# A change to a kernel

A Trainium2 kernel in raw Bass. Each change is traced through the code before it is run; then its result is given, and at the end why.

## The inputs

From the reference program:

~~~python
D_MODEL = 2048
BATCH = 1
SEQ = 256
DEPTH = 1
N_META = 16
D_ATTN = D_MODEL // 2
N_HEADS_SB = 16
HEAD_DIM_SB = D_ATTN // N_HEADS_SB
D_POOL = D_MODEL // 4
POOL_WINDOWS = (2, 4, 8, 16)
N_POOL_GROUPS = len(POOL_WINDOWS)
POOL_GROUP_DIM = D_POOL // N_POOL_GROUPS
D_CONV = D_MODEL // 4
CONV_WIDTH = 31
D_MIX = D_ATTN + D_POOL + D_CONV
D_IN_PROJ = 3 * D_ATTN + D_POOL + 2 * D_CONV
D_FF = ((8 * D_MODEL + 3 * 256 - 1) // (3 * 256)) * 256
BLOCK_Q = 128
EPS = 1e-6
kernel_name = "hybrid_stickbreak_pool_conformer_trunk"
_drawn_inputs = setup_inputs
def setup_inputs(seed: int = 0) -> dict:
    key = jax.random.key(seed)
    ks = jax.random.split(key, 20)
    f32 = jnp.float32
    def nrm(k, shape, scale):
        return jax.random.normal(k, shape, f32) * scale
    def gain(k, shape):
        return 1.0 + 0.05 * jax.random.normal(k, shape, f32)
    return {
        "x": nrm(ks[0], (BATCH, SEQ, D_MODEL), 1.0),
        "meta_tokens": nrm(ks[1], (N_META, D_MODEL), 1.0),
        "pre_mix_g": gain(ks[2], (DEPTH, D_MODEL)),
        "w_in": nrm(ks[3], (DEPTH, D_MODEL, D_IN_PROJ), D_MODEL ** -0.5),
        "w_pool": nrm(ks[4], (DEPTH, N_POOL_GROUPS, POOL_GROUP_DIM, POOL_GROUP_DIM), POOL_GROUP_DIM ** -0.5),
        "pool_scale": gain(ks[5], (DEPTH, D_POOL)),
        "w_dw": nrm(ks[6], (DEPTH, CONV_WIDTH, D_CONV), CONV_WIDTH ** -0.5),
        "b_dw": nrm(ks[7], (DEPTH, D_CONV), 0.02),
        "conv_ln_g": gain(ks[8], (DEPTH, D_CONV)),
        "conv_ln_b": nrm(ks[9], (DEPTH, D_CONV), 0.02),
        "w_pw": nrm(ks[10], (DEPTH, D_CONV, D_CONV), D_CONV ** -0.5),
        "mix_out_g": gain(ks[11], (DEPTH, D_MIX)),
        "w_out": nrm(ks[12], (DEPTH, D_MIX, D_MODEL), D_MIX ** -0.5),
        "post_mix_g": gain(ks[13], (DEPTH, D_MODEL)),
        "pre_ffn_g": gain(ks[14], (DEPTH, D_MODEL)),
        "w_gate": nrm(ks[15], (DEPTH, D_MODEL, D_FF), D_MODEL ** -0.5),
        "w_up": nrm(ks[16], (DEPTH, D_MODEL, D_FF), D_MODEL ** -0.5),
        "w_down": nrm(ks[17], (DEPTH, D_FF, D_MODEL), D_FF ** -0.5),
        "post_ffn_g": gain(ks[18], (DEPTH, D_MODEL)),
    }
def setup_inputs(seed=0):
    import zlib
    import numpy as np
    out = dict(_drawn_inputs(seed))
    spreads = {}
    factors = {'pool_scale': 2.684, 'b_dw': 3.513, 'conv_ln_b': 7.02}
    for name, (base, spread) in spreads.items():
        noise = np.random.default_rng([zlib.crc32(name.encode()), seed]).standard_normal(out[name].shape)
        drawn = base * np.exp(spread * noise) if base else spread * noise
        out[name] = __import__('jax').numpy.asarray(drawn.astype(out[name].dtype))
    for name, factor in factors.items():
        out[name] = (out[name] * factor).astype(out[name].dtype)
    return out
~~~

## The kernel

This version passes the check below. Parts that the changes do not touch are left out, as marked.

~~~python
from contextlib import ExitStack
import concourse.bass as bass
from concourse import mybir
F32 = mybir.dt.float32
F32R = mybir.dt.float32r
ALU = mybir.AluOpType
ACT = mybir.ActivationFunctionType
AX = mybir.AxisListType
P = 128
EPS = 1e-6
NEG = -1e30
WSLOTS = 4
CK = 4
BLK = 256
DCOLS = 512
LAG = 3
WARM_LOAD, WARM_SUM, WARM_ROWS, WARM_FFN = 5, 2, 10, 23
def build_trunk(nc, x, meta, pre_mix_g, w_in, w_pool, pool_scale, w_dw, b_dw, conv_ln_g, conv_ln_b, w_pw,
                mix_out_g, w_out, post_mix_g, pre_ffn_g, w_gate, w_up, w_down, post_ffn_g, out):
    _, SEQ, D = x.shape
    META = meta.shape[0]
    TOK = META + SEQ
    NQ = SEQ // P
    KT = D // P
    TAPS, DC = w_dw.shape[1], w_dw.shape[2]
    NPG, PG = w_pool.shape[1], w_pool.shape[2]
    DP = NPG * PG
    DA = D - DP - DC
    DH = 64
    FF = w_gate.shape[2]
    FT = FF // P
# ... lines 32 to 44 left out
    Q_FFN = Q_OUT + NOB * CK
    NFB = FF // BLK
    Q_DOWN = Q_FFN + 2 * CK * NFB
    DN = D // DCOLS
# ... lines 49 to 70 left out
    assert n_taps == len(TAP_ORDER)
    VEC_AT = CK
    HALF, QUART = D // 2, D // 4
    MSEG = P // META
    XBANKS = 6
# ... lines 76 to 78 left out
    PE_LNV = PE_LNM + 4
    PE_PW = PE_LNV + 9
    PE_SSC = PE_PW + 6
    PE_SSA = Q_OUT + 13
    X_AGAIN = Q_OUT + 14
    OUT_K = KT // 2
    SIDE_G = DN_OUT = D // DCOLS
    OUT_G = 2 * DN_OUT
    OC = OUT_K // 2
# ... lines 88 to 94 stand in the diff
    NFG = FF // DCOLS
    NG = NFG + DW
    SEVEN_F, SEVEN_U = (0, 1, 2, 3), (11, 12, 13, 14, 15, 16, 17, 18, 19)
    SUM_AT = {4: 11, 10: 12, 12: 13, 18: 14, 22: 15, 24: 16, 28: 17, 32: 18, 36: 19}
    SUM_NO = {d: i for i, d in enumerate(SUM_AT.values())}
    F_SUM_AT = {10: 0, 12: 1, 13: 2, 14: 3}
    WITH_SPARE, WITH_SLOTS = range(1, 10), range(1, 9)
    ROUND = ["PPPPPPPP"] + ["PZPZPZZP" if g in WITH_SPARE else "PPZPZPZP" for g in range(1, NFG)] + ["PPPPZPPZPPZPPZPZPZPZPP", "PPPZPZPZPZPZPZPZPZPZPP"]
    BEGIN = [Q_FFN + KT * g for g in range(NFG)] + [Q_DOWN + FT * n for n in range(DW)]
    END = Q_DOWN + DW * FT
# ... lines 105 to 108 left out
    TURNS = [in_turn(g) for g in range(NG)]
    SEVENS = [(g, d) for g in range(NG) for d, c in zip(TURNS[g], ROUND[g]) if c == "Z"]
    SEVEN_NO = {gd: z for z, gd in enumerate(SEVENS)}
    SEVENS_TO = [sum(1 for k, _ in SEVENS if k <= g) for g in range(NG)]
    FOLD = [2 * ROUND[g].rindex("Z") + 1 if "Z" in ROUND[g] else -1 for g in range(NG)]
    QUARTERS = [(0, 0), (0, 1), (1, 0), (1, 1)]
    INNER_AT = 5
    FOLDS_F = len(QUARTERS) * (NFG - 1)
    assert DW == 2 and ROUND[NG - 1].endswith("P" * (LAST // 2)) and all(d in SUM_NO for d in SEVEN_U)
    def place_of(q):
        g = max(g for g in range(NG) if BEGIN[g] <= q)
        ch = q - BEGIN[g]
        return g, ch, TURNS[g][ch // 2]
    IN_PRODUCT = {BEGIN[g] + 3: g for g in WITH_SPARE}
    IN_FOLD = {BEGIN[g + 1] + 1: g for g in WITH_SPARE}
# ... lines 124 to 132 left out
    RSLOTS = WSLOTS + 2
# ... lines 134 to 136 left out
    for q in range(Q_FFN, END):
        if q % 2 == 0:
            last_in.update({r: last_in.get(r, -1) for r in range(WSLOTS, RSLOTS)})
            roomy = place_of(q)[0] in WITH_SLOTS
            at = min(range(0, RSLOTS if roomy else WSLOTS, 2), key=lambda r: last_in[r])
# ... lines 142 to 150 left out
    with ExitStack() as ctx:
        top = [(nc.sbuf_base + 63) // 64 * 64]
        def place(nbytes):
            at = top[0]
# ... lines 155 to 158 left out
        CE = CK * BLK
        CST = 640
        raw = sb_at("raw", [P, WSLOTS, CE], F32, place(4 * WSLOTS * CE))
        w_hi = sb_at("w_hi", [P, WSLOTS, CE], F32R, place(4 * WSLOTS * CE))
        w_lo = sb_at("w_lo", [P, WSLOTS, CE], F32R, place(4 * WSLOTS * CE))
# ... lines 164 to 166 left out
        gmix = sb_at("gmix", [P, D], F32, a_in + 4 * (KT * 2 * TOK - D))
        gbc = sb_at("gbc", [P, D], F32, a_in)
        a_acc, a_sums = a_in + 4 * D, a_in + 4 * D + 4 * NQ * WIDE
# ... lines 170 to 175 left out
        ysb = sb_at("ysb", [P, NQ, D], F32, a_xt)
        tx = sb_at("tx", [P, 4, DCOLS], F32, a_xt)
        t_lo = sb_at("t_lo", [P, 4, DCOLS], F32R, a_xt)
        t_hi = sb_at("t_hi", [P, 4, DCOLS], F32R, a_xt + 16 * DCOLS)
        a_inner = top[0] + 4 * KT * SEQ + 4 * CST
        a_spare = a_inner + 4 * 4 * max(WITH_SPARE) * 2 * SEQ
        tx2 = sb_at("tx2", [P, 4, DCOLS], F32, a_spare)
        t_lo2 = sb_at("t_lo2", [P, 4, DCOLS], F32R, a_spare)
        t_hi2 = sb_at("t_hi2", [P, 4, DCOLS], F32R, a_spare + 16 * DCOLS)
        sums_of, hi_of, lo_of = (tx, tx2), (t_hi, t_hi2), (t_lo, t_lo2)
        raw_x = sb_at("raw_x", [P, 2, CE], F32, a_inner + 4 * 4 * max(WITH_SLOTS) * 2 * SEQ)
        def raw_of(q):
            r = raw_at(q)
            return raw[:, r, :] if r < WSLOTS else raw_x[:, r - WSLOTS, :]
# ... lines 190 to 195 stand in the diff
        diag = xs[:, 0, 0:NQ * P].rearrange("p (m t) -> p m t", m=NQ)
        a_y = place(4 * KT * SEQ)
        h2rows = sb_at("h2rows", [P, NQ, D], F32, a_y)
        sums_f = sb_at("sums_f", [P, len(SEVEN_F), 4, 2, P], F32R, a_y)
        gated = [sb_at("gated0", [P, DCOLS], F32, a_in + 4 * KT * 2 * SEQ), sb_at("gated1", [P, DCOLS], F32, a_inner + 4 * FT * 2 * SEQ)]
        assert 4 * DCOLS <= 8 * KT * (TOK - SEQ)
        sums_y = sb_at("sums_y", [P, max(len(SEVEN_U) - IN_U, 1), 3, 2, P], F32R, a_y)
        assert 32 * P * len(SEVEN_F) <= 4 * KT * SEQ and 24 * P * (len(SEVEN_U) - IN_U) <= 4 * KT * SEQ
        side = sb_at("side", [P, KT * SEQ], F32, a_y)
        a_c = place(4 * CST)
        cst = sb_at("cst", [P, CST], F32, a_c)
        cst_r = sb_at("cst_r", [P, CST], F32R, a_c)
        a_ff = place(4 * FT * 2 * SEQ)
        place(4 * DCOLS)
        assert a_inner == a_ff and a_spare + 32 * DCOLS <= a_ff + 4 * FT * 2 * SEQ
        ffn = sb_at("ffn", [P, FT, 2, SEQ], F32R, a_ff)
        AR = (FT - KT) * 2 * SEQ
        arena = sb_at("arena", [P, AR], F32, a_ff + 4 * KT * 2 * SEQ)
        arena_r = sb_at("arena_r", [P, AR], F32R, a_ff + 4 * KT * 2 * SEQ)
        assert top[0] <= nc.sbuf_usable_end
        def carve(tensor, at, *dims):
            n = 1
            for d in dims:
                n *= d
            ap = tensor[:, at:at + n]
            if len(dims) == 2:
                ap = ap.rearrange("p (a b) -> p a b", a=dims[0])
            if len(dims) == 3:
                ap = ap.rearrange("p (a b c) -> p a b c", a=dims[0], b=dims[1])
            return ap, at + n
        ident, c = carve(cst, 0, P)
        ones, c = carve(cst, c, P)
        NV = 3 * KT + PT + 3 * CT
        NB = NV - KT
        vec, c = carve(cst, c, NV)
        dw, c = carve(cst, c, TAPS * CT)
        eps, c = carve(cst, c, 1)
        ss0, c = carve(cst, c, 3)
        ssx, c = carve(cst, c, NQ, 2)
# ... lines 235 to 241 stand in the diff
        ssy, c = carve(cst, c, NQ, DN)
        ssr, c = carve(cst, c, NQ)
        r1, c = carve(cst, c, NQ)
        ssh, c = carve(cst, c, NQ)
        r2c, c = carve(cst, c, NQ)
        assert c <= CST
        V_PRE, V_MIX, V_FFN = 0, KT, 2 * KT
        V_PS, V_BDW = 3 * KT, 3 * KT + PT
# ... lines 250 to 257 left out
        assert c <= KT * SEQ
# ... lines 259 to 262 left out
        xsm = arena[:, c:c + D // MSEG]
# ... lines 264 to 305 left out
        ps = ctx.enter_context(nc.psum_tensor("ps", [P, 8, 512], F32))
        def sem(name):
            return ctx.enter_context(nc.semaphore(name))
        slot_free = sem("slot_free")
        raw_landed = [sem(f"raw_landed{s}") for s in range(RSLOTS)]
        hi_done, lo_done, chunks_used = sem("hi_done"), sem("lo_done"), sem("chunks_used")
        x_landed = [sem(f"x_landed{m}") for m in range(3)]
        grow_landed, vec_landed, sw_landed, gbc_landed, stored = (
            sem("grow_landed"), sem("vec_landed"), sem("sw_landed"), sem("gbc_landed"), sem("stored"))
        const_step, const_ready, pads_ready, pads0, lg_done = (
            sem("const_step"), sem("const_ready"), sem("pads_ready"), sem("pads0"), sem("lg_done"))
        signs_rounded, sp_hi_done, sp_lo_done = sem("signs_rounded"), sem("sp_hi_done"), sem("sp_lo_done")
        ss_dve, ss_act, r0_done, diag_made, xs_act, rows_scaled, half_hi, half_lo = (
            sem(n) for n in ("ss_dve", "ss_act", "r0_done", "diag_made", "xs_act", "rows_scaled", "half_hi", "half_lo"))
        blk_step, ssm_made, meta_turned, meta_kept, meta_done = (
            sem(n) for n in ("blk_step", "ssm_made", "meta_turned", "meta_kept", "meta_done"))
        grow_turned, grow_done, vec_turned, vec_done, u_made, u_hi, u_lo = (
            sem("grow_turned"), sem("grow_done"), sem("vec_turned"), sem("vec_done"), sem("u_made"), sem("u_hi"),
            sem("u_lo"))
        a_kept, gate_sig, glu_done, tap_done = sem("a_kept"), sem("gate_sig"), sem("glu_done"), sem("tap_done")
        pu_kept, pool_step, mix_made, pm_done, ssp_made, rp_done, pn_done, pool_hi, pool_lo = (
            sem("pu_kept"), sem("pool_step"), sem("mix_made"), sem("pm_done"), sem("ssp_made"), sem("rp_done"),
            sem("pn_done"), sem("pool_hi"), sem("pool_lo"))
        lnm_made, ln_cent, ln_sq, lnv_made, ln_r, ln_y, ln_act, pw_made, oc_done, ssc_made, rc_done, cn_done, \
            conv_hi, conv_lo = (sem(n) for n in ("lnm_made", "ln_cent", "ln_sq", "lnv_made", "ln_r", "ln_y", "ln_act",
                                                 "pw_made", "oc_done", "ssc_made", "rc_done", "cn_done",
                                                 "conv_hi", "conv_lo"))
        v_kept, q_kept, k_kept, vt_made, vt_kept = (
            sem("v_kept"), sem("q_kept"), sem("k_kept"), sem("vt_made"), sem("vt_kept"))
        z_made, zm_done, log_step, sp_done, sum_made, lw_done, wt_done, o_made, o_sq, o_hi, o_acc, o_lo = (
            sem(n) for n in ("z_made", "zm_done", "log_step", "sp_done", "sum_made", "lw_done", "wt_done", "o_made",
                             "o_sq", "o_hi", "o_acc", "o_lo"))
        ssa_made, ra_done, part_kept, out_half, y_done, y_sq, yg_done, ssr_done, r1_done = (
            sem(n) for n in ("ssa_made", "ra_done", "part_kept", "out_half", "y_done", "y_sq", "yg_done", "ssr_done",
                             "r1_done"))
        x_again, gmix_landed, tiles_added = sem("x_again"), sem("gmix_landed"), sem("tiles_added")
        rows_done, turned, h2_hi, h2_lo, h2_sq, r2c_done = (
# ... lines 343 to 350 stand in the diff
                                              "h2_kept", "h2_back0", "h2_back1"))
        h2_back = [h2_back0, h2_back1]
        def tiles(w):
            return w.rearrange("a (kt p) n -> p (a kt) n", p=P)
        win_v, wout_v, wg_v, wu_v, wd_v = tiles(w_in), tiles(w_out), tiles(w_gate), tiles(w_up), tiles(w_down)
        out_v = out.rearrange("a (m p) d -> p (a m) d", p=P)
        def acc_of(m, cols):
            n = cols.start // WIDE
            return f_acc[n][:, m, cols.start - n * WIDE:cols.stop - n * WIDE]
        def quarter(g, m, j):
            return ps[:, 4 * (g % 2) + 2 * j + m, :]
# ... lines 362 to 378 left out
        def _(sp_eng):
            sp_eng.dma_start(xr[:, 2, 0:D // MSEG], meta.rearrange("t (s c) -> (t s) c", s=MSEG)).then_inc(x_landed[2], 16)
            for m in range(NQ):
                sp_eng.dma_start(xr[:, m, :], x[0, m * P:(m + 1) * P, :]).then_inc(x_landed[m], 16)
            def load(src, kt, n0, q, slot, kts=CK, cols=BLK, wait=True):
                if wait:
                    sp_eng.wait_ge(lo_done, q - WSLOTS + 1)
                    if not isinstance(q, int):
                        sp_eng.sem_inc(slot_free, 1)
                sp_eng.dma_start(raw[:, slot, :].rearrange("p (k n) -> p k n", k=kts),
                                 src[:, kt:kt + kts, bass.ds(n0, cols)]).then_inc(raw_landed[slot], 16)
            for i in range(2):
                for b, col in enumerate((C_A, C_GATE)):
                    for s in range(CK):
                        q = Q_CONV + (2 * i + b) * CK + s
                        load(win_v, s * CK, col + i * BLK, q, s, wait=q >= WSLOTS)
# ... lines 395 to 401 left out
            for g in range(OUT_G):
                for s in range(OC):
                    q = Q_OUT + g * OC + s
                    load(wout_v, KT0[g < SIDE_G] + 2 * s, g % SIDE_G * DCOLS, q, q % WSLOTS, kts=2, cols=DCOLS)
            for q in range(Q_FFN, END):
                g, ch, d = place_of(q)
                kt = 2 * d + ch % 2
                if q == Q_FFN + 9:
                    sp_eng.wait_ge(rows_done, NQ * DN)
                    for m in range(NQ):
                        sp_eng.dma_start(out_v[:, m, :], h2rows[:, m, :]).then_inc(h2_kept, 16)
                r, p = RAW_AT[q], RAW_BEFORE[q]
                if p < 0:
                    sp_eng.wait_ge(h2_sq, NQ)
                elif p in POOL_NO:
                    sp_eng.wait_ge(lo_pool, POOL_NO[p] + 1)
                else:
                    sp_eng.wait_ge(lo_done, lo_by_dve(p))
                if p >= Q_FFN:
                    before, ch_b, d_b = place_of(p)
                    if (before, d_b) in SEVEN_NO:
                        sp_eng.wait_ge(t_made, 3 * SEVEN_NO[before, d_b] + 3)
                if g < NFG:
                    for j, src in enumerate((wg_v, wu_v)):
                        sp_eng.dma_start(raw_of(q)[:, j * DCOLS:(j + 1) * DCOLS],
                                         src[:, kt, g * DCOLS:(g + 1) * DCOLS]).then_inc(raw_landed[r], 16)
                else:
                    n0 = (g - NFG) * WIDE
                    sp_eng.dma_start(raw_of(q), wd_v[:, kt, n0:n0 + WIDE]).then_inc(raw_landed[r], 16)
            sp_eng.wait_ge(h2_kept, 16 * NQ)
# ... lines 432 to 444 stand in the diff
            pool.memset(ones, 1.0).then_inc(const_step, 1)
            pool.memset(eps, EPS).then_inc(const_step, 1)
            pool.memset(negtri, -1.0).then_inc(const_step, 1)
            pool.memset(negones, -1.0).then_inc(const_step, 1)
            pool.memset(mask, 0.0).then_inc(const_step, 1)
            pool.memset(blk, 1.0).then_inc(blk_step, 1)
            pool.wait_ge(const_step, 6)
            pool.wait_ge(blk_step, 1)
# ... lines 453 to 458 left out
            pool.affine_select(ident, ident, [[-1, P]], ALU.not_equal, 1.0, base=0,
# ... lines 460 to 462 left out
            for at, n, base in ((S0, P - META, META), (S1, P, 0), (S2, TOK - 2 * P, 0)):
                pool.affine_select(mask[:, at:at + n], mask[:, at:at + n], [[1, n]], ALU.is_gt, NEG, base=base,
                                   channel_multiplier=-1).then_inc(const_ready, 1)
            at = 0
            for v in (mix_out_g, pre_ffn_g, pool_scale, b_dw, conv_ln_g, conv_ln_b):
                n = v.shape[1] // P
                pool.dma_start(vrow[at:at + n, :], v.rearrange("a (c p) -> (a c) p", p=P)).then_inc(vec_landed, 16)
                at += n
# ... lines 471 to 494 left out
            pool.tensor_tensor(sq4[:, 0:2, :], sq4[:, 0:2, :], sq4[:, 2:4, :], ALU.add).then_inc(tiles_added, 1)
            pool.wait_ge(tiles_added, 1)
            pool.tensor_tensor(sq4[:, 0, :], sq4[:, 0, :], sq4[:, 1, :], ALU.add).then_inc(tiles_added, 1)
# ... lines 498 to 524 left out
        def x_turned(kt, lo=0, hi=SEQ):
            at = kt // XBANKS % 2 * SEQ
            return ps[:, 2 + kt % XBANKS, at + lo:at + hi]
        @block.scalar
        def _(act):
# ... lines 530 to 561 left out
            def input_tiles(kts):
                for kt in kts:
                    act.wait_ge(u_made, kt + 1)
                    act.activation(u[:, kt, 0, META:TOK], x_turned(kt), ACT.Copy,
                                   scale=vec[:, V_PRE + kt:V_PRE + kt + 1]).then_inc(u_hi, 1)
# ... lines 567 to 599 left out
            def y_squares(n, m):
# ... lines 601 to 603 left out
                act.activation(h2rows[:, NQ - 1, D - DCOLS:D], ysb[:, m, n * DCOLS:(n + 1) * DCOLS], ACT.Square,
                               accum_out=ssy[:, m, n:n + 1]).then_inc(y_sq, 1)
            for q in range(WSLOTS, Q_FFN):
# ... lines 607 to 664 left out
                if q == PE_MIX + LAG:
                    act.wait_ge(mix_made, 1)
                    for g in range(NPG):
                        act.activation(mf[:, g, :], ps[:, 5 + g // 2, (g % 2) * SEQ:(g % 2 + 1) * SEQ], ACT.Copy,
                                       scale=vec[:, V_PS + g:V_PS + g + 1]).then_inc(pm_done, 1)
# ... lines 670 to 716 left out
            def first_input_hi(m, *kts):
                for kt in kts:
                    act.wait_ge(turned, CK * m + kt // 2 * 2 + 2)
                    act.activation(uf[:, kt, 0, m * P:(m + 1) * P], turned_at(kt, m), ACT.Copy,
                                   scale=vec[:, V_FFN + kt:V_FFN + kt + 1]).then_inc(h2_hi, 1)
            def input_hi(quad):
                for kt in range(quad * CK, (quad + 1) * CK):
                    act.wait_ge(turned, 2 * quad * CK + CK + kt % CK + 1)
                    act.activation(uf[:, kt, 0, :], ps[:, 4 + kt % CK, 0:SEQ], ACT.Copy,
                                   scale=vec[:, V_FFN + kt:V_FFN + kt + 1]).then_inc(h2_hi, 1)
# ... lines 727 to 782 left out
            def row_sums_hi(d):
                i = SUM_NO[d] + len(SEVEN_F)
                act.wait_ge(s_step, 5 * (i + 1))
                if (NFG, d) not in SEVEN_NO:
                    act.wait_ge(chunks_used, Q_DOWN + 2 * TURNS[NFG].index(d) + 1)
                act.copy(three_sums_of(d, 0), sums_d[:, 0:3, :]).then_inc(s_hi, 1)
                act.copy(ffn[:, 2 * d, 0, P:SEQ], sums_d[:, 3, :]).then_inc(s_hi, 1)
            def squares(g, m, j, k):
                if k:
                    act.wait_ge(dsq_done, k)
                c = 2 * (g - NFG) + j
                act.activation(tx[:, 0, :], quarter(g, m, j), ACT.Square,
                               accum_out=ssd[:, m, c:c + 1]).then_inc(dsq_done, 1)
            def first_block_kept(g):
                act.wait_ge(t_used, 4 * SEVENS_TO[g])
                x0 = tx[:, 0, :] if g < NFG else f_acc[g - NFG][:, 0, 0:DCOLS]
                act.copy(x0, sevens_bank(g, 0)).then_inc(x0_kept, 1)
            for q in range(Q_FFN + 10, END + 4):
                if q in IN_FOLD:
                    first_block_kept(IN_FOLD[q])
                if q < END:
# ... lines 804 to 820 left out
                    if g == 0 and ch == 11:
                        act.wait_ge(h2_sq, NQ)
                        inv_rms(r2c, ssh, D, r2c_done)
# ... lines 824 to 832 left out
                    if g == NFG and ch == 4:
                        act.preload_act_table_set("natural_log_exp_and_others")
                        act.wait_ge(chunks_used, Q_DOWN)
                        act.dma_start(gbc[:, :], post_ffn_g.to_broadcast([P, D])).then_inc(gbc_landed, 16)
                g, ch, d = place_of(q - 4)
                if ch == FOLD[g] and q not in IN_FOLD:
                    first_block_kept(g)
                if g == NFG and ch == FT - 1:
                    for k, (m, j) in enumerate(QUARTERS):
                        act.wait_ge(fold_done, FOLDS_F + k + 1)
                        squares(g, m, j, k)
# ... lines 844 to 855 stand in the diff
                dve.wait_ge(hi_done, q + 1)
                dve.tensor_tensor(w_lo[:, slot, :], raw_of(q), hi_view(w_hi[:, slot, :]),
                                  ALU.subtract).then_inc(lo_done, 1)
            def split(q):
                split_lo(q, q % WSLOTS)
            for m in range(NQ):
                dve.wait_ge(x_landed[m], 16)
                dve.scalar_tensor_tensor(xs[:, m, 0:HALF], xr[:, m, 0:HALF], 1.0, xr[:, m, 0:HALF], ALU.mult, ALU.mult,
                                         accum_out=ssx[:, m, 0:1]).then_inc(ss_dve, 1)
                dve.wait_ge(ss_dve, 2 * m + 1)
                dve.wait_ge(ss_act, m + 2)
                dve.tensor_tensor(ss0[:, m:m + 1], ssx[:, m, 0:1], ssx[:, m, 1:2], ALU.add).then_inc(ss_dve, 1)
                dve.wait_ge(r0_done, m + 2)
                dve.wait_ge(const_ready, 1)
                dve.tensor_scalar(diag[:, m, :], ident, r0[:, m:m + 1], None, ALU.mult).then_inc(diag_made, 1)
# ... lines 871 to 876 left out
            dve.tensor_tensor(w_lo[:, 0, 0:DCOLS], raw[:, 0, 0:DCOLS], hi_view(w_hi[:, 0, 0:DCOLS]),
# ... lines 878 to 880 left out
            dve.tensor_tensor(w_lo[:, 0, DCOLS:CE], raw[:, 0, DCOLS:CE], hi_view(w_hi[:, 0, DCOLS:CE]),
# ... lines 882 to 890 left out
            def masked(pr):
                dve.wait_ge(z_made, pr + 1)
                dve.tensor_tensor(zm, ps[:, 5:7, 0:SM], mask2, ALU.add).then_inc(zm_done, 1)
            def softplus(pr):
                dve.wait_ge(lg_done, pr + 1)
                dve.scalar_tensor_tensor(sp, zm, 0.0, lg, ALU.max, ALU.add).then_inc(sp_done, 1)
# ... lines 897 to 901 left out
            def log_weights(pr):
# ... lines 903 to 905 left out
                dve.scalar_tensor_tensor(wt[:, pr % 2], ps[:, 5:7, 0:SM], 0.0, mask2,
                                         ALU.min, ALU.add).then_inc(lw_done, 1)
# ... lines 908 to 920 left out
            def attn_part(n, m):
                cols = slice(n * DCOLS, (n + 1) * DCOLS)
# ... lines 923 to 926 left out
            def gained(n, m):
                cols = slice(n * DCOLS, (n + 1) * DCOLS)
# ... lines 929 to 933 left out
            def rows(m, n):
                cols = slice(n * DCOLS, (n + 1) * DCOLS)
# ... lines 936 to 939 left out
            def first_input_lo(m, *kts):
                for kt in kts:
                    dve.wait_ge(h2_hi, CK * m + kt // 2 * 2 + 2)
                    cols = slice(m * P, (m + 1) * P)
# ... lines 944 to 951 left out
            for q in range(WSLOTS, Q_FFN):
# ... lines 953 to 1003 left out
                if q == PE_SSP + LAG + 1:
                    dve.wait_ge(pool_hi, 1)
                    at = DA // P
# ... lines 1007 to 1024 left out
                if q == PE_SSC + LAG + 1:
                    dve.wait_ge(conv_hi, 1)
                    at = (DA + DP) // P
# ... lines 1028 to 1128 left out
            def four_sums(i, hi, lo, r, s):
                a11, a12, a21, a22 = (r[:, k, m * P:(m + 1) * P] for m in range(2) for k in range(2))
                dve.tensor_tensor(r, hi_view(hi), hi_view(lo), ALU.add).then_inc(s_step, 1)
                dve.wait_ge(s_step, 5 * i + 1)
                dve.tensor_tensor(s[:, 0, :], a21, a22, ALU.add).then_inc(s_step, 1)
# ... lines 1134 to 1138 left out
            def input_sums(i):
                d = SEVEN_F[i]
                dve.wait_ge(h2_lo, KT + CK)
                dve.wait_ge(y_sq, NQ * DN)
                dve.wait_ge(yg_done, NQ * DN)
# ... lines 1144 to 1161 left out
            def folded(g, m, j):
                if g < NFG:
                    return tx[:, 2 * m + j, :]
                return f_acc[g - NFG][:, m, j * DCOLS:(j + 1) * DCOLS]
            def fold_sums(g):
                m1, m5, m7, m6 = (sevens_bank(g, k) for k in range(4))
                x0, x1, x2, x3 = (folded(g, m, j) for m, j in QUARTERS)
                dve.wait_ge(t_used, 4 * SEVENS_TO[g])
                dve.wait_ge(x0_kept, g)
                dve.tensor_tensor(x3, m6, x0, ALU.subtract).then_inc(x_step, 1)
                dve.wait_ge(x_step, 4 * g - 3)
                x12 = tx[:, 1:3, :] if g < NFG else f_acc[g - NFG].rearrange("p m (j w) -> p (m j) w", j=2)[:, 1:3, :]
                m57 = ps[:, 4 * ((g + 1) % 2) + 1:4 * ((g + 1) % 2) + 3, :]
                dve.tensor_tensor(x12, m57, x3.rearrange("p (a w) -> p a w", a=1).to_broadcast([P, 2, DCOLS]),
                                  ALU.add).then_inc(x_step, 2)
                dve.wait_ge(x_step, 4 * g - 1)
                dve.tensor_tensor(x3, m5, x2, ALU.add).then_inc(x_step, 1)
            def fold(g, m, j):
                dve.wait_ge(x_step, 4 * g)
                if g < NFG:
                    dve.wait_ge(chunks_used, BEGIN[g + 1])
                dve.tensor_tensor(quarter(g, m, j), quarter(g, m, j), folded(g, m, j),
                                  ALU.subtract if (m, j) == (1, 0) else ALU.add).then_inc(fold_done, 1)
            def fold_up(g):
                dve.tensor_tensor(ps[:, 4 * (g % 2) + 2:4 * (g % 2) + 4, :], ps[:, 4 * (g % 2) + 2:4 * (g % 2) + 4, :],
# ... lines 1187 to 1193 stand in the diff
                dve.tensor_tensor(f_acc[n][:, m, cols], quarter(g, m, j),
                                  gbc[:, n * WIDE + j * DCOLS:n * WIDE + (j + 1) * DCOLS], ALU.mult).then_inc(f_done, 1)
            for q in range(Q_FFN + 10, END + 4):
                if q < END:
                    g, ch, d = place_of(q)
                    z = SEVEN_NO.get((g, d))
                    if q in IN_PRODUCT:
                        weight_sums(q, z)
                    if 1 <= g <= NFG and ch == 3:
                        dve.wait_ge(chunks_used, BEGIN[g])
# ... lines 1204 to 1225 left out
                if g == NFG and ch == FT - 1:
                    dve.wait_ge(chunks_used, q - 3)
                    dve.wait_ge(gbc_landed, 16)
                    for m, j in QUARTERS:
                        fold(g, m, j)
                    for k, (m, j) in enumerate(QUARTERS):
                        scaled_quarter(g, m, j, k)
            last_x = f_acc[DW - 1][:, NQ - 1, DCOLS:WIDE]
            dve.wait_ge(x_step, 4 * (NG - 1))
            dve.tensor_copy(t_hi[:, 0, :], last_x).then_inc(x_hi, 1)
            dve.wait_ge(x_hi, 1)
            dve.tensor_tensor(t_lo[:, 3, :], last_x, hi_view(t_hi[:, 0, :]), ALU.subtract).then_inc(x_lo, 1)
            def last_fold(k):
                dve.wait_ge(half_made, k + 1)
                fold(NG - 1, *QUARTERS[k])
# ... lines 1241 to 1248 stand in the diff
                dve.wait_ge(h2_back[m], 16)
                for piece in OUT_PIECES[m]:
                    dve.scalar_tensor_tensor(acc_of(m, piece), acc_of(m, piece), rd[:, m:m + 1],
                                             h2rows[:, m, piece], ALU.mult, ALU.add).then_inc(res_done, 1)
            last_fold(0)
            last_fold(1)
            last_scaled(0)
            token_sum(0)
# ... lines 1257 to 1264 left out
        def _(pe):
            def products(q, slot, kts, rhs, outs, first, last, one_bank):
                pe.wait_ge(lo_done, q + 1)
                for k, kt in enumerate(kts):
                    x_hi, x_lo = rhs(kt)
                    for m in range(2):
                        at = slice(k * BLK + m * P, k * BLK + (m + 1) * P)
                        start = first and k == 0
                        pe.matmul(outs[m], w_hi[:, slot, at], x_hi, start=start and not (one_bank and m), stop=False,
                                  skip_group_check=True)
                        pe.matmul(outs[m], w_hi[:, slot, at], x_lo, start=False, stop=False, skip_group_check=True)
                        mm = pe.matmul(outs[m], w_lo[:, slot, at], x_hi, start=False,
                                       stop=last and k == len(kts) - 1, skip_group_check=True)
                mm.then_inc(chunks_used, 1)
            def pairs(q, slot, kts, fresh, bank, first, last):
                pe.wait_ge(lo_done, q + 1)
                for k, kt in enumerate(kts):
                    if fresh:
                        pe.wait_ge(h2_lo, kt + 1)
                    for m in range(2):
                        at = slice(k * BLK + m * P, k * BLK + (m + 1) * P)
                        pe.matmul(ps[:, bank + m, :].rearrange("p (a t) -> p a t", a=2), w_hi[:, slot, at],
                                  u[:, kt, :, 0:SEQ], start=first and k == 0, stop=False, skip_group_check=True)
                        mm = pe.matmul(ps[:, bank + m, 0:SEQ], w_lo[:, slot, at], u[:, kt, 0, 0:SEQ], start=False,
                                       stop=last and k == len(kts) - 1, skip_group_check=True)
                mm.then_inc(chunks_used, 1)
# ... lines 1291 to 1298 left out
            def column_sums(dst, srcs, made):
                for n, s in enumerate(srcs):
                    mm = pe.matmul(dst, ones, s, start=n == 0, stop=n == len(srcs) - 1)
                mm.then_inc(made, 1)
# ... lines 1303 to 1316 left out
            for h in range(2):
                mm = pe.transpose(ps[:, 0, SEQ + h * P:SEQ + (h + 1) * P], xsm[:, h * P:(h + 1) * P], ident)
            mm.then_inc(meta_turned, 1)
            keep_warm(WARM_ROWS)
            def turn_rows(m, kts):
                for kt in kts:
# ... lines 1323 to 1326 left out
                    o, cols = x_turned(kt, m * P, (m + 1) * P), slice(kt * P, (kt + 1) * P)
                    if n is None:
                        mm = pe.matmul(o, xr[:, m, cols], diag[:, m, :], start=True, stop=True)
                    else:
                        mm = pe.transpose(o, xs[:, m, cols], ident)
# ... lines 1332 to 1347 left out
            def first_proj(outs):
                for kt in range(KT):
# ... lines 1350 to 1355 left out
                    x_hi, x_lo = normed(kt)
                    for m in range(2):
                        at = slice(k * BLK + m * P, k * BLK + (m + 1) * P)
                        pe.matmul(outs[m], w_hi[:, q, at], x_hi, start=kt == 0, stop=False, skip_group_check=True)
                        pe.matmul(outs[m], w_hi[:, q, at], x_lo, start=False, stop=False, skip_group_check=True)
                        mm = pe.matmul(outs[m], w_lo[:, q, at], x_hi, start=False, stop=kt == KT - 1,
                                       skip_group_check=True)
# ... lines 1363 to 1385 left out
            def scores(pr):
# ... lines 1387 to 1394 left out
                for k, (at, t0) in enumerate(tiles_of):
                    for e in range(2):
                        half = slice(e * DH, e * DH + DH)
                        mm = pe.matmul(ps[:, 5 + e, at:at + TOK - t0], kb[g % 2][half, t, k * P:(k + 1) * P],
                                       qb[g % 2][half, t, t0 - META:SEQ], start=k == 0, stop=k == 2,
                                       skip_group_check=True)
                mm.then_inc(z_made, 1)
            def later_sums(pr):
# ... lines 1403 to 1410 left out
                for part in (sp_hi, sp_lo):
                    for e in range(2):
                        z = ps[:, 5 + e, :]
                        ends = z[:, SEQ - step:SEQ + step].rearrange("p (a t) -> p a t", a=2)[:, :, step - n2:step]
                        pe.matmul(z[:, P - META:SEQ], negones_r, part[:, e, S1:S2], start=False, stop=False,
                                  skip_group_check=True)
                        mm = pe.matmul(ends, negones_r,
# ... lines 1418 to 1420 left out
            def values(kt):
# ... lines 1422 to 1425 left out
                for k, (at, t0) in enumerate(tiles_of):
                    for e in range(2):
                        mm = pe.matmul(ps[e * DH:(e + 1) * DH, 7, t * SEQ + t0 - META:(t + 1) * SEQ],
                                       vT[g % 2][:, k, t * P + e * DH:t * P + (e + 1) * DH],
                                       wt[:, kt % 2, e, at:at + TOK - t0], start=k == 0, stop=k == 2,
                                       skip_group_check=True)
                mm.then_inc(o_made, 1)
            def side_work(q):
# ... lines 1434 to 1439 left out
                if q in VT_AT:
# ... lines 1441 to 1447 left out
                    for m in range(2):
                        for k in range(3):
                            mm = pe.transpose(ps[:, 5 + m, k * P:(k + 1) * P], vb[g % 2][:, m, k * P:(k + 1) * P], ident)
                    mm.then_inc(vt_made, 1)
                if q == PE_MIX:
# ... lines 1453 to 1455 left out
                    for g in range(NPG):
                        mm = pe.matmul(ps[:, 5 + g // 2, (g % 2) * SEQ:(g % 2 + 1) * SEQ], wpl[:, g, :],
# ... lines 1458 to 1470 left out
                if q in (PE_PW, PE_PW + 1):
# ... lines 1472 to 1474 left out
                    for m in range(2):
                        d0 = (2 * b + m) * P
                        for t in range(CT):
                            mm = pe.matmul(ps[:, b, m * SEQ:(m + 1) * SEQ], wpw[:, t, d0:d0 + P], mf[:, t, :],
# ... lines 1479 to 1484 left out
                if q == PE_SSA:
# ... lines 1486 to 1488 left out
                    for m in range(NQ):
                        mm = pe.matmul(ps[:, 4, m:m + 1], acc_o[:, m * P:(m + 1) * P], ones[:, 0:1], start=True, stop=True)
# ... lines 1491 to 1514 left out
            def out_products(g, s, halves):
# ... lines 1516 to 1524 left out
                for k in range(2):
                    kt = KT0[g < SIDE_G] + 2 * s + k
                    mv = slice(k * DCOLS, (k + 1) * DCOLS)
                    for m in halves:
# ... lines 1529 to 1533 left out
                        mm = pe.matmul(o, ffn[:, kt, 1, rows_m], w_hi[:, slot, mv], start=False, stop=last)
# ... lines 1535 to 1556 left out
            for s in range(OC):
                mm = out_products(OUT_G - 1, s, [0])
# ... lines 1559 to 1570 left out
            def left(g, kt, m):
                src = uf if g < NFG else ffn
                return [src[:, kt, h, m * P:(m + 1) * P] for h in range(2)]
            def right(q, j):
                at = slice(j * DCOLS, (j + 1) * DCOLS)
                return [w_hi[:, q % WSLOTS, at], w_lo[:, q % WSLOTS, at]]
            def weights_split(q):
                if q in POOL_NO:
                    pe.wait_ge(lo_pool, POOL_NO[q] + 1)
                else:
                    pe.wait_ge(lo_done, lo_by_dve(q))
            def plain_products(q, quarters):
                g, ch, d = place_of(q)
                kt, chs = 2 * d + ch % 2, 2 * len(ROUND[g])
                weights_split(q)
                if g >= NFG:
                    pe.wait_ge(f_lo, kt // 4 + 1)
                for m, j in quarters:
                    if g == 0:
                        pe.wait_ge(h2_lo, CK * m + kt + 1 if kt < CK else CK + kt + 1)
                    mm = three(quarter(g, m, j), left(g, kt, m), right(q, j), ch == 0, ch == chs - 1)
                return mm
            def seven_products(q, part=None):
# ... lines 1594 to 1618 left out
                three(quarter(g, 0, 1), row_sum(2), right(q + 1, 1)).then_inc(chunks_used, 1)
# ... lines 1620 to 1623 left out
                if part == 0:
                    pe.wait_ge(t_lo_done, 2 * z + 2)
                    three(quarter(g, 1, 0), left(g, 2 * d + 1, 1), weight_sum(3)).then_inc(t_used, 1)
# ... lines 1627 to 1631 left out
                three(m7, row_sum(3) if g < NFG else left(g, 2 * d, 1), weight_sum(2), begin, end).then_inc(t_used, 1)
                three(quarter(g, 1, 0), left(g, 2 * d + 1, 1), weight_sum(3)).then_inc(t_used, 1)
            def turn_inner(b):
                pe.wait_ge(p_done, NQ * (b + 1))
                for m in range(NQ):
                    for t in range(4):
                        at = t % 2 * SEQ + m * P
                        mm = pe.transpose(ps[:, 4 * (b % 2) + 2 + t // 2, at:at + P], gated[m][:, t * P:(t + 1) * P], ident)
                mm.then_inc(f_turned, 1)
# ... lines 1641 to 1644 left out
            for ch in range(2):
                plain_products(Q_FFN + ch, [(0, 0), (0, 1)])
# ... lines 1647 to 1651 left out
            for ch in range(2):
                plain_products(Q_FFN + ch, [(1, 0), (1, 1)]).then_inc(chunks_used, 1)
            for ch in range(2, KT):
# ... lines 1655 to 1658 left out
                plain_products(Q_FFN + ch, QUARTERS).then_inc(chunks_used, 1)
            for g in range(1, NG):
                if g == 1:
                    pe.wait_ge(h2_lo, CK + KT)
                else:
                    pe.wait_ge(x_step, 4 * (g - 1))
                chs = 2 * len(ROUND[g])
                for ch in range(chs if g < NG - 1 else chs - LAST):
                    q = BEGIN[g] + ch
                    if g <= NFG and ch == 2 and g not in WITH_SPARE:
                        turn_inner(g - 1)
                    if (g, TURNS[g][ch // 2]) not in SEVEN_NO:
                        plain_products(q, QUARTERS).then_inc(chunks_used, 1)
                        if g in WITH_SPARE and ch == 4:
                            seven_products(q - 2, 1)
# ... lines 1674 to 1690 stand in the diff
    import numpy as np
    import concourse.bacc as bacc
    from concourse.bass_utils import run_bass_kernel_spmd
    nc = bacc.Bacc("TRN2", target_bir_lowering=False, num_devices=1)
    arrays, args = {}, []
    for name in _INS:
        a = np.ascontiguousarray(inputs[name])
        arrays[f"in_{name}"] = a
        args.append(nc.dram_tensor(f"in_{name}", a.shape, mybir.dt.from_np(a.dtype), kind="ExternalInput").ap())
# ... lines 1700 to 1703 left out
~~~

## The check

Each version is built for the chip and then run in the instruction-level simulator with its race detector on. The run must end, and the outputs must be finite and agree with the reference within bounds. A version can fail by a data race, a semaphore race, a deadlock, NaN or inf, wrong values, a read of memory that it has not written, or a refusal by the build. The simulator fills memory that was never written with NaN and refuses most reads of bytes that still belong to an earlier tile. The race detector takes semaphore waits and drains, with what follows from them, as order. Queue order serves between TensorE's matmuls and transposes, except in the row-tile case below; on another engine it does not order a compute instruction's write after an earlier compute instruction's read, whatever the distance. It also counts as data races, when nothing orders them, two engines on one PSUM bank and 32-partition quadrant, reads included; two matmuls from different row tiles of one tiling mode into one bank and quadrant; and two Pool instructions in which different Q7 cores both read or both write the same 16 partitions, the cores being counted from each operand's start partition. A wait on an engine's compute instruction covers its earlier compute instructions. Most reads of SBUF or PSUM bytes last written under another tensor's name are refused, padding included.

## Change 1, to the kernel above

~~~diff
--- before.py
+++ after.py
@@ -88,7 +88,9 @@
     KT0 = {True: DA // P, False: 0}
     pool_bank = [0, 5]
     OUT_PIECES = [[slice(0, D // 2), slice(D // 2, D)],
-                  [slice(0, D // 2), slice(D // 2, 3 * D // 4), slice(3 * D // 4, 7 * D // 8), slice(7 * D // 8, D)]]
+                  [slice(D // 4, D // 2), slice(D // 2, 3 * D // 4), slice(3 * D // 4, 7 * D // 8), slice(7 * D // 8, D)]]
+    TURNED_PIECES = [slice(0, D // 8), slice(D // 8, D // 4)]
+    STORE_ORDER = [("dve", 0), ("dve", 0), ("dve", 1), ("act", 1), ("dve", 1), ("act", 1), ("dve", 1), ("dve", 1)]
     LAST = 4
     WIDE = 2 * DCOLS
     DW = D // WIDE
@@ -190,6 +192,7 @@
         def raw_pair(q):
             r = raw_at(q)
             return raw[:, r:r + 2, :] if r < WSLOTS else raw_x[:, :, :]
+        diag_d = tx[:, 1, 0:P]
         rows_u = tx[:, 0, :].rearrange("p (k t) -> p k t", k=2)
         sums_w = tx[:, 1, :].rearrange("p (s t) -> p s t", s=4)
         xs = sb_at("xs", [P, NQ, D], F32, a_xt)
@@ -235,7 +238,7 @@
         ident_r, _ = carve(cst_r, c, P)
         blk, c = carve(cst, c, P)
         r0, c = carve(cst, c, 3)
-        ssd, c = carve(cst, c, NQ, DN)
+        ssd, c = carve(cst, c, NQ, DN + 1)
         sst, c = carve(cst, c, NQ)
         rd, c = carve(cst, c, NQ)
         ra, c = carve(cst, c, NQ)
@@ -343,8 +346,9 @@
             sem(n) for n in ("rows_done", "turned", "h2_hi", "h2_lo", "h2_sq", "r2c_done"))
         lo_pool = sem("lo_pool")
         silu_done, p_done, f_hi, f_lo = (sem(n) for n in ("silu_done", "p_done", "f_hi", "f_lo"))
-        dsq_done, f_done, sst_done, rd_done, res_done, half_made = (
-            sem(n) for n in ("dsq_done", "f_done", "sst_done", "rd_done", "res_done", "half_made"))
+        dsq_done, f_done, sst_done, rd_done, res_done, half_made, res_act, diag_d_made, piece_made = (
+            sem(n) for n in ("dsq_done", "f_done", "sst_done", "rd_done", "res_done", "half_made", "res_act", "diag_d_made",
+                             "piece_made"))
         t_made, t_hi_done, t_lo_done, t_used, s_step, s_hi, s_lo, x0_kept, x_step, fold_done, x_hi, x_lo, \
             ident_rounded, f_turned, h2_kept, h2_back0, h2_back1 = (sem(n) for n in ("t_made", "t_hi_done", "t_lo_done", "t_used", "s_step", "s_hi", "s_lo",
                                               "x0_kept", "x_step", "fold_done", "x_hi", "x_lo", "ident_rounded", "f_turned",
@@ -432,13 +436,20 @@
             sp_eng.wait_ge(t_used, 4 * len(SEVENS))
             for m in range(NQ):
                 sp_eng.dma_start(h2rows[:, m, :], out_v[:, m, :]).then_inc(h2_back[m], 16)
-            n = 0
-            for m in range(NQ):
-                for cols in OUT_PIECES[m]:
+            by_dve = [(m, cols) for m in range(NQ) for cols in OUT_PIECES[m]]
+            n, n_act = 0, 0
+            for eng, m in STORE_ORDER:
+                if eng == "dve":
+                    cols = by_dve[n][1]
                     n += 1
                     sp_eng.wait_ge(res_done, n)
-                    sp_eng.dma_start(out_v[:, m, cols], acc_of(m, cols)).then_inc(stored, 16)
-            sp_eng.wait_ge(stored, 16 * n)
+                else:
+                    cols = TURNED_PIECES[n_act]
+                    n_act += 1
+                    sp_eng.wait_ge(res_act, n_act)
+                sp_eng.dma_start(out_v[:, m, cols], acc_of(m, cols)).then_inc(stored, 16)
+            assert n == len(by_dve) and n_act == len(TURNED_PIECES)
+            sp_eng.wait_ge(stored, 16 * (n + n_act))
         @block.gpsimd
         def _(pool):
             pool.memset(ident, 0.0).then_inc(const_step, 1)
@@ -844,12 +855,21 @@
             for k, (m, j) in enumerate(QUARTERS):
                 if k < len(QUARTERS) - 1:
                     act.wait_ge(fold_done, FOLDS_F + len(QUARTERS) + k + 1)
+                    squares(NG - 1, m, j, len(QUARTERS) + k)
                 else:
-                    act.wait_ge(half_made, len(QUARTERS))
-                squares(NG - 1, m, j, len(QUARTERS) + k)
+                    for h in range(2):
+                        act.wait_ge(half_made, len(QUARTERS) + h)
+                        act.wait_ge(dsq_done, len(QUARTERS) + k + h)
+                        act.activation(tx[:, 0, h * BLK:(h + 1) * BLK], quarter(NG - 1, m, j)[:, h * BLK:(h + 1) * BLK],
+                                       ACT.Square, accum_out=ssd[:, m, DN - 1 + h:DN + h]).then_inc(dsq_done, 1)
                 if j == 1:
                     act.wait_ge(sst_done, m + 1)
                     inv_rms(rd[:, m:m + 1], sst[:, m:m + 1], D, rd_done)
+            act.wait_ge(rd_done, NQ)
+            act.activation(diag_d, ident, ACT.Copy, scale=rd[:, NQ - 1:NQ]).then_inc(diag_d_made, 1)
+            for k, cols in enumerate(TURNED_PIECES):
+                act.wait_ge(piece_made, k + 1)
+                act.copy(acc_of(NQ - 1, cols), ps[:, 4 + k, 0:D // 8]).then_inc(res_act, 1)
         @block.vector
         def _(dve):
             def split_lo(q, slot):
@@ -1187,7 +1207,7 @@
                                   tx.rearrange("p (m j) w -> p j m w", j=2)[:, 1], ALU.add).then_inc(fold_done, 2)
             def scaled_quarter(g, m, j, k):
                 n = g - NFG
-                dve.wait_ge(dsq_done, k + 1)
+                dve.wait_ge(dsq_done, k + 2 if n == DW - 1 and (m, j) == QUARTERS[-1] else k + 1)
                 if n < DW - 1 or (m, j) != QUARTERS[-1]:
                     dve.wait_ge(fold_done, FOLDS_F + k + 1)
                 cols = slice(j * DCOLS, (j + 1) * DCOLS)
@@ -1241,8 +1261,9 @@
             def last_scaled(k):
                 scaled_quarter(NG - 1, *QUARTERS[k], len(QUARTERS) + k)
             def token_sum(m):
-                dve.wait_ge(dsq_done, len(QUARTERS) + 2 * m + 2)
-                dve.tensor_reduce(sst[:, m:m + 1], ssd[:, m, :], AX.X, ALU.add).then_inc(sst_done, 1)
+                parts = DN + 1 if m == NQ - 1 else DN
+                dve.wait_ge(dsq_done, len(QUARTERS) + 2 * m + 2 + parts - DN)
+                dve.tensor_reduce(sst[:, m:m + 1], ssd[:, m, 0:parts], AX.X, ALU.add).then_inc(sst_done, 1)
             def residual(m):
                 dve.wait_ge(rd_done, m + 1)
                 dve.wait_ge(f_done, len(QUARTERS) + 2 * m + 2)
@@ -1674,17 +1695,39 @@
                     elif ch % 2 == 0:
                         seven_products(q, 0 if g in WITH_SPARE and ch == 2 else None)
             late = [(0, 0, FT - LAST, FT - 1), (0, 1, FT - LAST, FT - 1), (0, 0, FT - 1, FT), (0, 1, FT - 1, FT),
-                    (1, 0, FT - LAST, FT), (1, 1, FT - LAST, FT)]
+                    (1, 0, FT - LAST, FT)]
             for m, j, c0, c1 in late:
                 for ch in range(c0, c1):
-                    if (m, j) == QUARTERS[-1] and ch == FT - 2:
-                        pe.wait_ge(x_lo, 1)
-                        pe.wait_ge(ident_rounded, 1)
-                        for part in (t_hi[:, 0, :], t_lo[:, 3, :]):
-                            pe.matmul(quarter(NG - 1, m, j), ident_r, part, start=False, stop=False)
                     mm = plain_products(BEGIN[NG - 1] + ch, [(m, j)])
                 if c1 == FT:
                     mm.then_inc(half_made, 1)
+            m, j = QUARTERS[-1]
+            for ch in range(FT - LAST, FT - 2):
+                plain_products(BEGIN[NG - 1] + ch, [(m, j)])
+            pe.wait_ge(x_lo, 1)
+            pe.wait_ge(ident_rounded, 1)
+            for part in (t_hi[:, 0, :], t_lo[:, 3, :]):
+                pe.matmul(quarter(NG - 1, m, j), ident_r, part, start=False, stop=False)
+            for h in range(2):
+                cols = slice(h * BLK, (h + 1) * BLK)
+                for ch in range(FT - 2, FT):
+                    q = BEGIN[NG - 1] + ch
+                    kt, at = 2 * TURNS[NG - 1][ch // 2] + ch % 2, slice(j * DCOLS + h * BLK, j * DCOLS + (h + 1) * BLK)
+                    rhs = [w[:, q % WSLOTS, at] for w in (w_hi, w_lo)]
+                    weights_split(q)
+                    lhs = left(NG - 1, kt, m)
+                    for n, (a, b) in enumerate(((0, 0), (0, 1), (1, 0))):
+                        mm = pe.matmul(quarter(NG - 1, m, j)[:, cols], lhs[a], rhs[b], start=False, stop=ch == FT - 1 and n == 2,
+                                       skip_group_check=h == 1)
+                mm.then_inc(half_made, 1)
+            pe.wait_ge(h2_back[NQ - 1], 16)
+            pe.wait_ge(x_step, 4 * (NG - 1))
+            pe.wait_ge(x0_kept, NG - 1)
+            for k, cols in enumerate(TURNED_PIECES):
+                pe.matmul(ps[:, 4 + k, 0:D // 8], ident, h2rows[:, NQ - 1, cols], start=True, stop=False)
+            pe.wait_ge(diag_d_made, 1)
+            for k, cols in enumerate(TURNED_PIECES):
+                pe.matmul(ps[:, 4 + k, 0:D // 8], diag_d, acc_of(NQ - 1, cols), start=False, stop=True).then_inc(piece_made, 1)
 _INS = ['x', 'meta_tokens', 'pre_mix_g', 'w_in', 'w_pool', 'pool_scale', 'w_dw', 'b_dw', 'conv_ln_g', 'conv_ln_b',
         'w_pw', 'mix_out_g', 'w_out', 'post_mix_g', 'pre_ffn_g', 'w_gate', 'w_up', 'w_down', 'post_ffn_g']
 def kernel(**inputs):
~~~

### Trace

1. Hunks in order.
- `OUT_PIECES[1]` starts at column 512. `TURNED_PIECES` is 0:256 and 256:512. `STORE_ORDER` has 6 "dve" and 2 "act" entries.
- `diag_d = tx[:, 1, 0:P]`, a new view in the `a_xt` region.
- `ssd` grows to `DN + 1` = 5 columns per row block, 2 more floats in `cst`.
- New semaphores `res_act`, `diag_d_made`, `piece_made`.
- The SP store loop follows `STORE_ORDER`.
- ScalarE: the last quarter is squared in two halves on `half_made` 4 and 5, then `diag_d` is written, then banks 4 and 5 are copied into `acc_of(1, cols)`.
- `scaled_quarter`: the last quarter waits on `dsq_done` k+2.
- `token_sum`: 5 parts for m=1.
- TensorE: the last quarter's final two chunks are split into column halves, each raising `half_made`, followed by four matmuls into banks 4 and 5.

2. Constants. D=2048, NQ=2, FT=5632/128=44, NFG=11, DW=2, NG=13, DN=4, BLK=256, WIDE=1024. The last group is g=12, so `quarter(g, m, j)` = `ps[:, 4 * (g % 2) + 2 * j + m, :]` gives bank 2j+m. `QUARTERS[-1]` = (1,1) is bank 3, all 128 partitions, 512 fp32 columns. `sevens_bank` is defined in omitted lines. `m57` for g=12 takes banks 5 and 6.

3. Store loop. `by_dve` has 2+4 = 6 entries and `STORE_ORDER` has six "dve" entries with m = 0,0,1,1,1,1, matching. The two "act" entries match `TURNED_PIECES`. The assert holds. `res_done` reaches 6 from `residual`, `res_act` reaches 2, and `stored` reaches 128. For m=1 the columns are 0:256, 256:512, 512:1024, 1024:1536, 1536:1792, 1792:2048, which cover the row once. Each piece lies inside one `WIDE` block of `acc_of`.

4. Space in `cst`. Up to `blk`: 128+128+NV+TAPS·CT+1+3+4+128. The definitions of PT and CT are omitted. With 512/128 = 4 each, NV = 48+4+12 = 64 and `dw` = 124, a sum of 580. The tail adds 3+10+2+2+2+8+2+2+2+2 = 35, for 615 ≤ 640. `ident_r` overlays `blk` and is not counted twice. `assert c <= CST` holds.

5. `half_made` counts. `late` now raises it at (0,0,43,44), (0,1,43,44) and (1,0,40,44), giving 1, 2, 3. The new loop raises it to 4 on the last matmul of h=0 and to 5 on the last matmul of h=1. `last_fold(k)` waits for k+1, which for k=0..2 is unchanged. ScalarE waits for 4+h. All values are reached.

6. `dsq_done` counts. Group 11 gives 1..4, and k=0..2 of group 12 give 5..7. For k=3, h=0 waits for 4+3+0 = 7 and raises 8, and h=1 waits for 8 and raises 9. `token_sum(0)` waits for 6 and reduces 4 parts. `token_sum(1)` waits for 4+2+2+1 = 9 and reduces 5 parts. `scaled_quarter` for the last quarter has k=7 and waits for 9, so its VectorE read of bank 3 follows both ScalarE reads. For m=1, `ssd` columns 0 and 1 come from group 11, column 2 from (1,0), columns 3 and 4 from the halves. Column `ssd[:, 0, 4]` is never written, and `0:parts` with parts=4 never reads it. No count is left unmet.

7. Bank 3: is ScalarE's h=0 read kept apart from TensorE's h=1 writes?
- TensorE h=0: six matmuls into `quarter(12,1,1)[:, 0:256]`, the last with `mm.then_inc(half_made, 1)`, value 4.
- TensorE h=1: the only waits before its six matmuls are `weights_split(q)` for chunks 42 and 43. These are the same `lo_pool` or `lo_done` values that h=0 already passed. The matmuls write `[:, 256:512]` of the same bank 3, partitions 0..127.
- ScalarE h=0: `act.wait_ge(half_made, len(QUARTERS) + h)` with value 4 and `dsq_done` ≥ 7, then the activation reads bank 3 columns 0:256.
- The wait at 4 puts the read after the h=0 matmuls only. It is not after the h=1 matmuls, since that needs 5. The h=1 matmuls are not after the read either, since that needs a TensorE wait on `dsq_done` ≥ 8, and none is printed. The next TensorE waits (`h2_back`, `x_step`, `x0_kept`, `diag_d_made`) come after the h=1 matmuls.
- Does `dsq_done` ≥ 7 add order? It follows `fold_done` for (1,0), which follows `half_made` 3, earlier than both halves. It adds none.
- The Trainium skill, "PSUM — Partial Sum Buffer", states that two engines on one bank and quadrant at once collide even at disjoint columns, and that guarding must go by bank and quadrant, not by address. The check counts the same pairing as a data race.
- In the old code the single wait for 4 covered every matmul into bank 3. The split removes that cover. A ScalarE read and six TensorE writes on bank 3, in all four quadrants, are unordered on every schedule.

8. Banks 4 and 5, first matmuls. They follow `x_step` ≥ 48 and `x0_kept` ≥ 12, which cover the VectorE reads in `fold_sums(12)` and the ScalarE copy in `first_block_kept(12)`. Group 11's quarters used banks 4..7 and were read by `squares` and `scaled_quarter`. Their order against group 12's sevens lies in omitted lines of `seven_products`. `h2_back[1]` ≥ 16 covers the `h2rows` read, written under that name by the DMA. Each bank has its own `start=True`, so the two groups do not clear each other's bits. All operands are F32 in SBUF with a 256-column output, which is legal.

9. `diag_d`. It is written under `tx` after `rd_done` ≥ 2, which also guards the same-engine read of `rd`. `t_lo` overlays `tx`, and the late read is `t_lo[:, 3, :]`, a different slice from `tx[:, 1]`. `rd_done` 2 follows `sst_done` 2, `dsq_done` 9 and `half_made` 5, so all earlier TensorE reads of that region are covered. TensorE reads it after `diag_d_made`. The product is a diagonal of `rd` times `acc_of`, added to `h2rows`, the same value as `residual`.

10. `acc_of(1, 0:512)` is `f_acc[0][:, 1, 0:512]`, written by `scaled_quarter(11, 1, 0, 2)` on VectorE. `token_sum(1)` is a later VectorE instruction, and its `sst_done` leads through `rd_done` to `diag_d_made`, so the write precedes TensorE's read. ScalarE overwrites each piece after `piece_made` k+1, which covers the matmul that read it. While ScalarE reads bank 4, TensorE writes bank 5, a different bank. `residual(1)` no longer touches columns 0:512. The tail order on VectorE is in omitted lines, and the printed waits form no cycle.

11. Removed block. The `x_lo` and `ident_rounded` waits reappear before the two `ident_r` matmuls, after chunks 40 and 41 as before. Nothing is lost there.

12. Weighing. Counts, space, names and values close. One fault stands, from step 7: ScalarE reads bank 3 at `half_made` 4 while the h=1 matmuls write the other columns of that bank with no wait between them. It is present on every schedule and is met before the new work on banks 4 and 5. A refusal over the accumulation group flags, with `stop=True` on h=0 and `skip_group_check` only on h=1, would rest on behaviour that the printed lines do not show, so it ranks below. The forecast is a data race in the form of a PSUM bank conflict.

Verdict before the run: it fails with a data race (chance of passing: 6 in 100).

### Result

The version failed with a data race.

~~~text
PsumBankConflict: PSUM bank conflict (core 0): Activation READ(ps) and the earlier PE WRITE(ps) both use PSUM bank 3, partitions 0-31, and nothing orders them: the earlier instruction is PE instruction #5552 and engine Activation is only synchronized with PE instructions through #5546.
Prior Instruction I-12419 :  PE Matmult out=[dt.float32@ps_set+1792:[[4096, 128], [1, 256]]] in=[dt.float32r@w_hi_50_set+3840:[[4096, 128], [1, 256]], dt.float32r@ffn_76_set+22400:[[22528, 128], [1, 128]]] start_tensor_calc=False stop_tensor_calc=True tile_size=(128, 128) tile_position=(0, 0)  update:S[half_made]++1
Current Instruction I-3181 : ACT Activation wait:S[dsq_done]>=7 out=[dt.float32@tx_60_set:[[2048, 128], [1, 256]], dt.float32@cst_74_set+591:[[640, 128], [1, 1]]] in=[dt.float32@ps_set+1536:[[4096, 128], [1, 256]], 0, 1, 0] func=ActivationFunctionType.Square  update:S[dsq_done]++1
~~~

## Trying a fix

Step 7 found this: the Activation READ waits on `dsq_done` >= 7 and `half_made` 4, so it knows PE only through #5546, while PE #5552, `ps` offset 1792, ends the h=1 writes to bank 3. Both half reads must wait for `half_made` 5; column halves of one bank cannot be handed over separately.

~~~diff
--- before.py
+++ after.py
@@ -859,5 +859,5 @@
                 else:
                     for h in range(2):
-                        act.wait_ge(half_made, len(QUARTERS) + h)
+                        act.wait_ge(half_made, len(QUARTERS) + 1)
                         act.wait_ge(dsq_done, len(QUARTERS) + k + h)
                         act.activation(tx[:, 0, h * BLK:(h + 1) * BLK], quarter(NG - 1, m, j)[:, h * BLK:(h + 1) * BLK],
~~~

`half_made` reaches 5 on the last matmul into bank 3, so both ScalarE reads follow all twelve split matmuls, and the VectorE read still follows `dsq_done` 9. No TensorE wait depends on these squares before that increment, so no cycle arises. The risk left is a fault hidden behind this one, in the left-out VectorE tail or the new work on banks 4 and 5, where the printed waits close. Chance of passing: 86 in 100.

The patched version passed the check.

The run confirms that with `half_made` 5 on both half reads the version passes; it was not run on a chip. The patch cures the fault. It gives up the overlap of the h=0 square with the h=1 matmuls, so in the printed lines value 4 of `half_made` no longer releases anything. A TensorE wait for `dsq_done` 8 before the h=1 matmuls would be another place, and loses that overlap too. So the try's "must wait" and "cannot be handed over separately" are too strict: the halves can be handed over one at a time if TensorE waits for the first read.

## Why change 1 failed

The deciding rule is the check's, and the Trainium skill, "PSUM — Partial Sum Buffer", states it too: two engines on one bank and quadrant need order even at disjoint columns. That page measures an error status and wrong data for colliding readers on trn2, so a run on a chip would go wrong whenever the two overlap (not run). Before the change, the count that ScalarE awaited was raised by the last matmul into the bank.

The trace in hindsight. Step 7 decided it, and the run of the patched version bears it out. Step 4 guessed PT and CT as 4; the offset `cst_74_set+591` agrees, being 580+3+5+3. Step 8 rested on left-out lines of `sevens_bank` and `seven_products`, step 10 on the left-out VectorE tail; the patched version keeps the matmuls into banks 4 and 5, so the check accepts that order there. Step 12's doubt about a refusal over group flags is settled: the patched version keeps those flags and passed.

To carry over. When a change splits a matmul output into column pieces so that another engine can read the first piece early, check whether the pieces share a PSUM bank and quadrant. If they do, the read needs an order against every matmul into that bank and quadrant, not only those of its own columns: its wait must cover the last of them, or the later ones must wait for the read.
